# Layer-0 attention: moving the q and k head transposes from TensorE/PSUM/ScalarE to VectorE 32×32 block transposes

A Trainium2 kernel in raw Bass, reviewed for correctness before it was run.

## The reference

~~~python
import jax, jax.numpy as jnp
from jax import lax
import numpy as np
D_MODEL = 2048
BATCH = 1
SEQ = 256
DEPTH = 2
N_MIXERS = 2
N_HEADS = 16
HEAD_DIM = D_MODEL // N_HEADS
ATTN_WIDTH = N_HEADS * HEAD_DIM
MOBA_BLOCK = 256
MOBA_TOPK = 3
Q_CHUNK = 8
ROPE_THETA = 10000.0
CONV_WIDTH = D_MODEL
CONV_K = 31
RMS_EPS = 1e-6
LN_EPS = 1e-5
NEG = -1e30
N_ATTN_LAYERS = (DEPTH + 1) // 2
N_CONV_LAYERS = DEPTH // 2
kernel_name = "hybrid_moba_conformer_sandwich"
def rms_norm(x, g):
    xf = x.astype(jnp.float32)
    y = xf * lax.rsqrt(jnp.mean(xf * xf, axis=-1, keepdims=True) + RMS_EPS)
    return (y * g.astype(jnp.float32)).astype(x.dtype)
def layer_norm(x, g, b):
    xf = x.astype(jnp.float32)
    mu = jnp.mean(xf, axis=-1, keepdims=True)
    var = jnp.mean(jnp.square(xf - mu), axis=-1, keepdims=True)
    y = (xf - mu) * lax.rsqrt(var + LN_EPS)
    return (y * g.astype(jnp.float32) + b.astype(jnp.float32)).astype(x.dtype)
def apply_rope(t):
    s, d = t.shape[2], t.shape[3]
    half = d // 2
    inv_freq = 1.0 / (ROPE_THETA ** (jnp.arange(half, dtype=jnp.float32) * 2.0 / d))
    ang = jnp.arange(s, dtype=jnp.float32)[:, None] * inv_freq[None, :]
    cos, sin = jnp.cos(ang), jnp.sin(ang)
    tf = t.astype(jnp.float32)
    t1, t2 = tf[..., :half], tf[..., half:]
    return jnp.concatenate([t1 * cos - t2 * sin, t2 * cos + t1 * sin], axis=-1).astype(t.dtype)
def moba_attention(q, k, v):
    b, h, s, d = q.shape
    nb = -(-s // MOBA_BLOCK)
    pad = nb * MOBA_BLOCK - s
    kp = jnp.pad(k, ((0, 0), (0, 0), (0, pad), (0, 0)))
    vp = jnp.pad(v, ((0, 0), (0, 0), (0, pad), (0, 0)))
    k_blk = kp.reshape(b, h, nb, MOBA_BLOCK, d)
    v_blk = vp.reshape(b, h, nb, MOBA_BLOCK, d)
    k_mean = jnp.mean(k_blk.astype(jnp.float32), axis=3)
    scale = d ** -0.5
    q_blk = jnp.arange(s) // MOBA_BLOCK
    gate = jnp.einsum('bhsd,bhnd->bhsn', q.astype(jnp.float32), k_mean)
    past = jnp.arange(nb)[None, :] < q_blk[:, None]
    gate = jnp.where(past, gate, NEG)
    kk = min(MOBA_TOPK, nb)
    _, sel = lax.top_k(gate, kk)
    sel_valid = sel < q_blk[:, None]
    b_idx = jnp.arange(b)[:, None, None, None]
    h_idx = jnp.arange(h)[None, :, None, None]
    n_chunks = s // Q_CHUNK
    def chunk(c):
        start = c * Q_CHUNK
        qc = lax.dynamic_slice_in_dim(q, start, Q_CHUNK, axis=2)
        selc = lax.dynamic_slice_in_dim(sel, start, Q_CHUNK, axis=2)
        validc = lax.dynamic_slice_in_dim(sel_valid, start, Q_CHUNK, axis=2)
        j = start // MOBA_BLOCK
        k_own = lax.dynamic_index_in_dim(k_blk, j, axis=2, keepdims=False)
        v_own = lax.dynamic_index_in_dim(v_blk, j, axis=2, keepdims=False)
        k_sel = k_blk[b_idx, h_idx, selc]
        v_sel = v_blk[b_idx, h_idx, selc]
        s_own = jnp.einsum('bhqd,bhkd->bhqk', qc, k_own).astype(jnp.float32) * scale
        s_sel = jnp.einsum('bhqd,bhqnkd->bhqnk', qc, k_sel).astype(jnp.float32) * scale
        qpos = start + jnp.arange(Q_CHUNK)
        kpos = j * MOBA_BLOCK + jnp.arange(MOBA_BLOCK)
        s_own = jnp.where(kpos[None, :] <= qpos[:, None], s_own, NEG)
        s_sel = jnp.where(validc[..., None], s_sel, NEG)
        scores = jnp.concatenate(
            [s_own, s_sel.reshape(b, h, Q_CHUNK, kk * MOBA_BLOCK)], axis=-1)
        p = jax.nn.softmax(scores, axis=-1).astype(v.dtype)
        p_own = p[..., :MOBA_BLOCK]
        p_sel = p[..., MOBA_BLOCK:].reshape(b, h, Q_CHUNK, kk, MOBA_BLOCK)
        return (jnp.einsum('bhqk,bhkd->bhqd', p_own, v_own)
                + jnp.einsum('bhqnk,bhqnkd->bhqd', p_sel, v_sel))
    outs = lax.map(chunk, jnp.arange(n_chunks))
    return outs.transpose(1, 2, 0, 3, 4).reshape(b, h, s, d)
def moba_mixer(hn, w_in, w_out):
    b, s, _ = hn.shape
    proj = hn @ w_in
    q, k, v, z = jnp.split(proj, 4, axis=-1)
    to_heads = lambda t: t.reshape(b, s, N_HEADS, HEAD_DIM).transpose(0, 2, 1, 3)
    q, k, v = apply_rope(to_heads(q)), apply_rope(to_heads(k)), to_heads(v)
    o = moba_attention(q, k, v).transpose(0, 2, 1, 3).reshape(b, s, ATTN_WIDTH)
    return (o * jax.nn.silu(z)) @ w_out
def conformer_mixer(hn, w_in, b_in, w_dw, b_dw, ln_g, ln_b, w_out, b_out):
    proj = hn @ w_in
    ab = proj[..., :2 * CONV_WIDTH] + b_in
    z = proj[..., 2 * CONV_WIDTH:]
    a, g = jnp.split(ab, 2, axis=-1)
    u = a * jax.nn.sigmoid(g)
    u = lax.conv_general_dilated(
        u, w_dw[:, None, :].astype(u.dtype), window_strides=(1,),
        padding=((CONV_K - 1, 0),), dimension_numbers=('NWC', 'WIO', 'NWC'),
        feature_group_count=CONV_WIDTH) + b_dw
    u = jax.nn.silu(layer_norm(u, ln_g, ln_b))
    return (u * jax.nn.silu(z)) @ w_out + b_out
def setup_inputs(seed: int = 0) -> dict:
    key = jax.random.key(seed)
    ks = jax.random.split(key, 16)
    f32 = jnp.float32
    nrm = lambda k, shape, scale: jax.random.normal(k, shape, f32) * scale
    return {
        "x": nrm(ks[0], (BATCH, SEQ, D_MODEL), 1.0),
        "pre_norm_g": 1.0 + nrm(ks[1], (DEPTH, D_MODEL), 0.05),
        "post_norm_g": 1.0 + nrm(ks[2], (DEPTH, D_MODEL), 0.05),
        "attn_w_in": nrm(ks[3], (N_ATTN_LAYERS, D_MODEL, 4 * ATTN_WIDTH), D_MODEL ** -0.5),
        "attn_w_out": nrm(ks[4], (N_ATTN_LAYERS, ATTN_WIDTH, D_MODEL), ATTN_WIDTH ** -0.5),
        "conv_w_in": nrm(ks[5], (N_CONV_LAYERS, D_MODEL, 3 * CONV_WIDTH), D_MODEL ** -0.5),
        "conv_b_in": nrm(ks[6], (N_CONV_LAYERS, 2 * CONV_WIDTH), 0.02),
        "conv_w_dw": nrm(ks[7], (N_CONV_LAYERS, CONV_K, CONV_WIDTH), CONV_K ** -0.5),
        "conv_b_dw": nrm(ks[8], (N_CONV_LAYERS, CONV_WIDTH), 0.02),
        "conv_ln_g": 1.0 + nrm(ks[9], (N_CONV_LAYERS, CONV_WIDTH), 0.05),
        "conv_ln_b": nrm(ks[10], (N_CONV_LAYERS, CONV_WIDTH), 0.02),
        "conv_w_out": nrm(ks[11], (N_CONV_LAYERS, CONV_WIDTH, D_MODEL), CONV_WIDTH ** -0.5),
        "conv_b_out": nrm(ks[12], (N_CONV_LAYERS, D_MODEL), 0.02),
    }
def reference(x, pre_norm_g, post_norm_g, attn_w_in, attn_w_out, conv_w_in, conv_b_in,
              conv_w_dw, conv_b_dw, conv_ln_g, conv_ln_b, conv_w_out, conv_b_out):
    for i in range(DEPTH):
        hn = rms_norm(x, pre_norm_g[i])
        li = i // N_MIXERS
        if i % N_MIXERS == 0:
            y = moba_mixer(hn, attn_w_in[li], attn_w_out[li])
        else:
            y = conformer_mixer(hn, conv_w_in[li], conv_b_in[li], conv_w_dw[li], conv_b_dw[li],
                                conv_ln_g[li], conv_ln_b[li], conv_w_out[li], conv_b_out[li])
        x = x + rms_norm(y, post_norm_g[i])
    return x
_drawn_inputs = setup_inputs
def setup_inputs(seed=0):
    import zlib
    import numpy as np
    out = dict(_drawn_inputs(seed))
    spreads = {}
    factors = {'conv_b_in': 4.332, 'conv_ln_b': 4.847}
    for name, (base, spread) in spreads.items():
        noise = np.random.default_rng([zlib.crc32(name.encode()), seed]).standard_normal(out[name].shape)
        drawn = base * np.exp(spread * noise) if base else spread * noise
        out[name] = __import__('jax').numpy.asarray(drawn.astype(out[name].dtype))
    for name, factor in factors.items():
        out[name] = (out[name] * factor).astype(out[name].dtype)
    return out
~~~

## The kernel before

This version passed the check below.

Parts that the change does not touch are left out, as marked.

~~~python
import numpy as np
from contextlib import ExitStack
import concourse.bass as bass
from concourse import mybir
P = 128
SEQ = 256
D = 2048
MT = SEQ // P
KT = D // P
NCOL = 512
SL_K = 2
SLICES = KT // SL_K
RING = 4
LOADS = 4
G = 4
NG = D // NCOL
HALF = 64
TAPS = 31
PAD = TAPS - 1
UW = PAD + SEQ
SCALE = float(P) ** -0.5
RMS_EPS = 1e-6
LN_EPS = 1e-5
S_QKVZ = 0
S_OUT0 = S_QKVZ + 4 * NG * SLICES
S_AG = S_OUT0 + NG * SLICES
S_Z = S_AG + 2 * NG * SLICES
S_OUT1 = S_Z + NG * SLICES
V_PRE0, V_PRE1, V_BA, V_BG, V_BDW, V_LNG, V_LNB = range(0, 7 * KT, KT)
NPRE = 2 * KT
NVEC = 5 * KT
ROOT_AT = 27
STAT_AT = 25
GATE_AT = (26, 28, 30)
ROWS_AT = (7, 9, 11, 23)
LEAD = 2
SPLIT_AFTER = ((), (), (2,), (3,), (4, 5), (6,), (7, 8), (9,))
FINE = 2
SQUARES_AFTER = (1, 2, 3, 5)
STAGED = 4
OUT_PARTS = ([slice(c, c + NCOL) for c in range(0, D, NCOL)],
             [slice(0, 768), slice(768, 1408), slice(1408, 1792), slice(1792, D)])
DW_ROWS = TAPS * KT // 4
def build(nc, x, pre_g, post_g, w_in0, w_out0, w_in1, b_in, w_dw, b_dw, ln_g, ln_b, w_out1, b_out,
          rope_cos, rope_sin, identity, causal, out):
    f32, f32r = mybir.dt.float32, mybir.dt.float32r
    ALU, ACT, AX = mybir.AluOpType, mybir.ActivationFunctionType, mybir.AxisListType
    ctx = ExitStack()
    with ctx:
        def sem(name):
            return ctx.enter_context(nc.semaphore(name))
        arena = ctx.enter_context(nc.sbuf_tensor("arena", [P, 207 * 256], f32))
        KB = 1024
        base = nc.sbuf_base - 207 * KB
        def at(name, offset, shape, dt=f32):
            size = 4
            for n in shape[1:]:
                size *= n
            if dt == mybir.dt.bfloat16:
                size //= 2
            assert offset + size <= 207 * KB, name
            return nc.alloc_sbuf_tensor_at(name, shape, dt, offset=base + offset)
        raw = at("raw", 0, [P, LOADS, 4, NCOL])
        w_hi = at("w_hi", 32 * KB, [P, RING, SL_K, NCOL], f32r)
        w_lo = at("w_lo", 48 * KB, [P, RING, SL_K, NCOL], f32r)
        xrow = at("xrow", 64 * KB, [P, MT, D])
        A = 80 * KB
        xT_hi = at("xT_hi", A, [P, KT, SEQ], f32r)
        xT_lo = at("xT_lo", A + 16 * KB, [P, KT, SEQ], f32r)
        gpost0 = at("gpost0", A, [P, D])
        B = 112 * KB
        uT_hi = at("uT_hi", B, [P, KT, SEQ], f32r)
        uT_lo = at("uT_lo", B + 16 * KB, [P, KT, SEQ], f32r)
        c_row = at("c_row", B, [P, MT, D])
        z_row1 = at("z_row1", B + 16 * KB, [P, MT, D])
        y1 = at("y1", B, [P, MT, D])
        gpost1 = at("gpost1", B + 16 * KB, [P, D])
        bout = at("bout", B + 24 * KB, [P, D])
        Dr = 144 * KB
        q_row = at("q_row", Dr, [P, MT, NCOL])
        k_row = at("k_row", Dr + 4 * KB, [P, MT, NCOL])
        rope_t = at("rope_t", Dr + 8 * KB, [P, MT, NCOL])
        qT = at("qT", Dr + 12 * KB, [P, G, SEQ])
        kT = at("kT", Dr + 16 * KB, [P, G, SEQ])
        probs = at("probs", Dr + 20 * KB, [P, G, 3 * P])
        junk0 = at("junk0", Dr + 12 * KB, [P, NCOL])
# ... lines 87 to 94 left out
        C = 176 * KB
# ... lines 96 to 128 left out
        acc = ctx.enter_context(nc.psum_tensor("acc", [P, 2, MT, NCOL], f32))
        X = [ctx.enter_context(nc.psum_tensor(f"X{i}", [P, NCOL], f32)) for i in range(4)]
        raw_ready = [sem(f"raw_ready{i}") for i in range(LOADS)]
        hi_ready = [sem(f"hi_ready{i}") for i in range(RING)]
        lo_ready = [sem(f"lo_ready{i}") for i in range(RING)]
        w_used = [sem(f"w_used{i}") for i in range(RING)]
        first_hi = [sem(f"first_hi{i}") for i in range(RING)]
        first_lo = [sem(f"first_lo{i}") for i in range(RING)]
        first_used = [sem(f"first_used{i}") for i in range(RING)]
        rows_out = sem("rows_out")
        acc_read = sem("acc_read")
        tile_in = [sem(f"tile_in{i}") for i in range(2 * FINE - 1)]
        half_in = sem("half_in")
        x_in = [sem(f"x_in{i}") for i in range(6)]
        tile_xhi, tile_xlo = sem("tile_xhi"), sem("tile_xlo")
        tile_whi, tile_wlo = sem("tile_whi"), sem("tile_wlo")
        tile_T = sem("tile_T")
        ident_in = sem("ident_in")
        pre_in = sem("pre_in")
        vec_in = sem("vec_in")
        dw_in = sem("dw_in")
        rope_in = sem("rope_in")
        gpost0_in = sem("gpost0_in")
        bcast1_in = sem("bcast1_in")
        vec_T = sem("vec_T")
        vec_ready = sem("vec_ready")
        const_set = sem("const_set")
        xT_done = sem("xT_done")
        xhi_ready = sem("xhi_ready")
        xlo_ready = sem("xlo_ready")
        ssq_ready = sem("ssq_ready")
        ms_ready = sem("ms_ready")
        rms_ready = sem("rms_ready")
        rope_step = sem("rope_step")
        qT_done, kT_done = sem("qT_done"), sem("kT_done")
        qT_ready, kT_ready = sem("qT_ready"), sem("kT_ready")
        s_done = sem("s_done")
        max_ready = sem("max_ready")
        negmax_ready = sem("negmax_ready")
        p_ready = sem("p_ready")
        pT_done = sem("pT_done")
        pT_ready = sem("pT_ready")
        inv_ready = sem("inv_ready")
        pv_done = sem("pv_done")
        u_ready = sem("u_ready")
        uT_done = sem("uT_done")
        uhi_ready, ulo_ready = sem("uhi_ready"), sem("ulo_ready")
        sum_ready = sem("sum_ready")
        x1_ready = [sem("x1_ready0"), sem("x1_ready1")]
        agT_done = sem("agT_done")
        sig_ready = sem("sig_ready")
        pad_set = sem("pad_set")
        gated = sem("gated")
        conv_step = sem("conv_step")
        conv_done = sem("conv_done")
        masked = sem("masked")
        cR_done = sem("cR_done")
        c_ready = sem("c_ready")
        bn_ready = sem("bn_ready")
        mv_ready = sem("mv_ready")
        var_ready = sem("var_ready")
        rstd_ready = sem("rstd_ready")
        stat_ready = sem("stat_ready")
        centred = sem("centred")
        norm_ready = sem("norm_ready")
        zT_done = sem("zT_done")
        silu_ready = sem("silu_ready")
        t_ready = sem("t_ready")
        vhi_ready, vlo_ready = sem("vhi_ready"), sem("vlo_ready")
# ... lines 198 to 207 left out
        def rounds(first, it, per, s):
            in_loop = first == S_AG and not isinstance(it, int)
            shift = RING if in_loop or first + s >= S_AG + RING else 0
            return it * (per // RING) + (first + s - shift) // RING + 1
# ... lines 212 to 229 left out
        def _(sp):
            def load(first, it, per, j, w, col):
                u = first // 2 + j
                slot = u % LOADS
                if first or not isinstance(it, int) or it or j >= LOADS:
                    for i in (0, 1):
                        sp.wait_ge(lo_ready[(2 * u + i) % RING],
# ... lines 237 to 242 left out
            def x_load(first, last):
                c = slice(first * SEQ, (last + 1) * SEQ)
                sp.dma_start(xrow[:, :, c], xv[:, :, c]).then_inc(x_in[x_chunk(first)], 16)
            def w_load(n, first, last, done):
                k = 2 * SL_K * n
                sp.dma_start(raw[:, n, first:last + 1], wv[:, k + first:k + last + 1, 0:NCOL]).then_inc(done, 16)
            x_load(0, 0)
            w_load(0, 0, 0, tile_in[0])
# ... lines 251 to 281 left out
            def pair_load(i, j):
                    u = S_AG // 2 + j
                    for r in (0, 1):
                        old = 2 * j + r - 2 * LOADS
                        if not isinstance(i, int):
                            sp.wait_ge(lo_ready[old % RING], rounds(S_AG, i, 16, old))
                        elif 0 <= old < RING:
# ... lines 289 to 320 left out
        def _(pe):
# ... lines 322 to 331 left out
            def slice_products(first, it, per, s, hi, lo):
# ... lines 333 to 344 left out
                last.then_inc(w_used[slot], 1)
            def pair_T(rows, bank, tile):
                for i in range(2):
                    for m in range(MT):
# ... lines 349 to 365 left out
            def input_T(layer, h):
# ... lines 367 to 382 left out
                else:
                    pair_T(xrow, X[h % 4], 2 * h).then_inc(xT_done, 1)
            def staged_products(h):
                slot = h % RING
# ... lines 387 to 400 left out
                slot = t // 2
                n = t // 2 + 1
                passes = [(xT_hi, w_hi, (of_tile(t, tile_xhi, xhi_ready, n), of_tile(t, tile_whi, hi_ready[slot], 1))),
                          (xT_lo, w_hi, (of_tile(t, tile_xlo, xlo_ready, n),)),
                          (xT_hi, w_lo, (of_tile(t, tile_wlo, lo_ready[slot], 1),))]
                for p, (xs, ws, needs) in enumerate(passes):
                    for which, count in needs:
                        pe.wait_ge(which, count)
                    for m in range(MT):
                        last = nc.tensor.matmul(acc[:, 0, m], xs[:, t, m * P:(m + 1) * P], ws[:, slot, t % 2],
                                                start=(t == 0 and p == 0), stop=False)
                if t % 2:
                    last.then_inc(w_used[slot], 1)
            def first_block():
                tile_products(0)
                input_T(0, 1)
                tile_products(1)
                tile_products(2)
                input_T(0, 2)
                tile_products(3)
                input_T(0, 3)
                for h in range(FINE, SLICES):
                    if h < STAGED:
                        staged_products(h)
                    else:
                        pe.wait_ge(xlo_ready, h + 1)
                        slice_products(S_QKVZ, 0, 32, h, xT_hi, xT_lo)
                    if h + 2 < SLICES:
                        input_T(0, h + 2)
            def keep_clock(n):
                for _ in range(n):
                    nc.tensor.matmul(acc[:, 0, 0], idle[:], idle[:].rearrange("p (o c) -> p o c", o=1)
                                     .to_broadcast([P, NCOL // P, P]), start=True, stop=True)
            pe.wait_ge(const_set, 1)
            keep_clock(8)
            pe.wait_ge(ident_in, 16)
            pe.wait_ge(pre_in, 16)
            nc.tensor.transpose(X[3][:, 0:NPRE], pre_rows[:], ident[0:NPRE, 0:NPRE]).then_inc(vec_T, 1)
            input_T(0, 0)
            first_block()
            def scores(g, h):
                s = X[h]
                nc.tensor.matmul(s[:, P:2 * P], qT[:, h, P:SEQ], kT[:, h, 0:P], start=True, stop=True)
                nc.tensor.matmul(s[:, 0:P], qT[:, h, 0:P], kT[:, h, 0:P], start=True, stop=True)
                nc.tensor.matmul(s[:, 2 * P:3 * P], qT[:, h, P:SEQ], kT[:, h, P:SEQ], start=True, stop=True
                                 ).then_inc(s_done, 1)
            def probs_T(g, h):
                pe.wait_ge(p_ready, G * g + h + 1)
                for i in range(3):
                    last = nc.tensor.transpose(X[h][:, i * P:(i + 1) * P], probs[:, h, i * P:(i + 1) * P], ident[:])
                last.then_inc(pT_done, 1)
            def values(g):
                pe.wait_ge(pT_ready, G * (g + 1))
                pe.wait_ge(rows_out, 4 * g + 3)
                for h in range(G):
                    c = slice(h * P, (h + 1) * P)
                    nc.tensor.matmul(X[0][:, c], pT[:, h, 0:P], v_row[:, 0, c], start=True, stop=True)
                    nc.tensor.matmul(X[1][:, c], pT[:, h, P:2 * P], v_row[:, 0, c], start=True, stop=False)
                    last = nc.tensor.matmul(X[1][:, c], pT[:, h, 2 * P:3 * P], v_row[:, 1, c],
                                            start=False, stop=True)
                last.then_inc(pv_done, 1)
            def gated_T(g):
                pe.wait_ge(u_ready, g + 1)
                pair_T(u_row, X[2], 0)
                pair_T(u_row, X[3], 2).then_inc(uT_done, 1)
            def group(g, first):
                for s in range(SLICES if first else 0, 4 * SLICES):
                    if s % SLICES == 0 and not (first and s < 2 * SLICES):
                        pe.wait_ge(rows_out, 4 * g + s // SLICES - 1)
                    slice_products(S_QKVZ, g, 32, s, xT_hi, xT_lo)
                    if s == 3 and not first:
                        gated_T(g - 1)
                    if s == 9 and first:
                        pe.wait_ge(vec_in, 16 * 4)
                        nc.tensor.transpose(X[1][:, 0:NVEC], vec_rows[:], ident[0:NVEC, 0:NVEC])
                        pe.wait_ge(dw_in, 16)
                        for q in range(4):
                            last = nc.tensor.transpose(X[0][:, q * DW_ROWS:(q + 1) * DW_ROWS], dw_rows[:, q, :],
                                                       ident[0:DW_ROWS, 0:DW_ROWS])
                        last.then_inc(vec_T, 1)
                    if s == 14:
                        pe.wait_ge(rope_step, 6 * g + 3)
                        if first:
                            pe.wait_ge(vec_ready, 2)
                        else:
                            pe.wait_ge(u_ready, g)
                        pair_T(q_row, X[0], 0)
                        pair_T(q_row, X[1], 2).then_inc(qT_done, 1)
                    if s == 20:
                        pe.wait_ge(rope_step, 6 * g + 6)
                        if not first:
                            pe.wait_ge(ulo_ready, g)
                        pair_T(k_row, X[2], 0)
                        pair_T(k_row, X[3], 2).then_inc(kT_done, 1)
                    if s == 22:
                        pe.wait_ge(qT_ready, g + 1)
                        pe.wait_ge(kT_ready, g + 1)
                        for h in range(G):
                            scores(g, h)
                    if s in (26, 27):
                        for h in (0, 1) if s == 26 else (2, 3):
                            probs_T(g, h)
                    if s == 30:
                        values(g)
            group(0, True)
            with pe.Fori(1, NG) as g:
                group(g, False)
            for s in range(4 * SLICES):
                if s % SLICES == 0:
                    acc_free(16 + s // SLICES)
                if s % 2 == 0 and s < SLICES:
                    pe.wait_ge(ulo_ready, s // 2 + 1)
                if s < 4 * SLICES - RING:
                    slice_products(S_OUT0, 0, 0, s, uT_hi, uT_lo)
                if s == 3:
                    gated_T(NG - 1)
            last_slices = range(4 * SLICES - RING, 4 * SLICES)
            for s in last_slices:
                pe.wait_ge(lo_ready[s % RING], rounds(S_OUT0, 0, 0, s))
                last = row_products(S_OUT0, s, 0, uT_hi, uT_lo)
            last.then_inc(row0_done, 1)
            for s in last_slices:
                if s == last_slices[-1]:
                    pe.wait_ge(ulo_ready, NG)
                    row_T(0, 0)
                    row_T(1, 0)
                row_products(S_OUT0, s, 1, uT_hi, uT_lo).then_inc(w_used[s % RING], 1)
            acc_free(20)
            def first_rows(h, m):
# ... lines 530 to 555 left out
            def conv_input_pair(h, buf, first):
                pe.wait_ge(rows_out, 20 + h + 1)
                if not first:
                    pe.wait_ge(sig_ready, h)
                pair_T(ag_row[:, buf], X[0], 0)
                pair_T(ag_row[:, buf], X[1], 2).then_inc(agT_done, 1)
            def two_blocks(i, first):
                for s in range(SLICES if first else 0, 2 * SLICES):
# ... lines 564 to 568 left out
                    slice_products(S_AG, i, 16, s, xT_hi, xT_lo)
                    if s == 1 and not first:
                        conv_input_pair(2 * i - 1, 1, False)
                    if s == 9:
# ... lines 573 to 595 left out
            def gate_T(n):
# ... lines 597 to 599 left out
                for b in range(2):
                    last = pair_T(z_row1, X[2 + b], 4 * n + 2 * b)
                last.then_inc(zT_done, 1)
            for s in range(4 * SLICES):
# ... lines 604 to 639 left out
        def _(act):
            def high(first, it, per, s):
# ... lines 642 to 648 left out
                if apart(first, it, s):
                    nc.scalar.activation(w_first[s][0][:], raw[:, u % LOADS, 2 * half:2 * half + 2], ACT.Copy
                                         ).then_inc(first_hi[s], 1)
                    return
                if first or not isinstance(it, int) or it or s >= RING:
                    act.wait_ge(w_used[slot], rounds(first, it, per, s) - 1)
                nc.scalar.activation(w_hi[:, slot], raw[:, u % LOADS, 2 * half:2 * half + 2], ACT.Copy
                                     ).then_inc(hi_ready[slot], 1)
            def block_rows(first, it, per, s, dst, scale, func=ACT.Copy):
                act.wait_ge(w_used[RING - 1], rounds(first, it, per, s))
                par = ((first + s) // SLICES) % 2
                for m in range(MT):
                    last = nc.scalar.activation(dst[:, m], acc[:, par, m], func, scale=scale[:, m:m + 1])
                last.then_inc(rows_out, 1)
            def row_high(h, m):
# ... lines 664 to 666 left out
                for c in range(2):
                    t = 2 * h + c
                    last = nc.scalar.activation(
                        xT_hi[:, t, m * P:(m + 1) * P], X[h % 4][:, c * SEQ + m * P:c * SEQ + (m + 1) * P], ACT.Copy,
                        scale=vec[:, V_PRE1 + t:V_PRE1 + t + 1])
                last.then_inc(xhi_ready, 1)
            def input_high(layer, n, vcol):
                act.wait_ge(xT_done, units(n, 1) if layer else n + 1)
                for c in range(2):
                    t = 2 * n + c
                    last = nc.scalar.activation(
                        xT_hi[:, t], X[n % 4][:, c * SEQ:(c + 1) * SEQ], ACT.Copy,
                        scale=vec[:, vcol + t:vcol + t + 1])
                last.then_inc(xhi_ready, 1)
            def squares(junk, row, m, n, before):
                if before:
                    act.wait_ge(ssq_ready, before)
                nc.scalar.activation(junk, row, ACT.Square, accum_out=ssq[:, m, n:n + 1]).then_inc(ssq_ready, 1)
            act.dma_start(pre_rows[:], pre_g.rearrange("l (t c) -> (l t) c", c=P)).then_inc(pre_in, 16)
            act.dma_start(ident[:], identity).then_inc(ident_in, 16)
            act.wait_ge(vec_T, 1)
            nc.scalar.activation(vec[:, 0:NPRE], X[3][:, 0:NPRE], ACT.Copy).then_inc(vec_ready, 1)
            act.wait_ge(vec_ready, 1)
            def input_squares(junk, n, m, before):
# ... lines 691 to 694 left out
            def tile_high(t):
                h, c = t // 2, t % 2
                if t:
                    ready, n = of_tile(t, tile_T, xT_done, h + 1)
                    act.wait_ge(ready, n)
                    nc.scalar.activation(xT_hi[:, t], X[t][:, 0:SEQ], ACT.Copy,
                                         scale=vec[:, V_PRE0 + t:V_PRE0 + t + 1]
                                         ).then_inc(xhi_ready if c else tile_xhi, 1)
                if t == 2 * FINE - 1:
                    act.wait_ge(raw_ready[0], 16)
                else:
                    act.wait_ge(tile_in[t], 16)
                nc.scalar.activation(w_hi[:, h, c], raw[:, 0, t], ACT.Copy
                                     ).then_inc(hi_ready[h] if c else tile_whi, 1)
            for h in range(SLICES):
# ... lines 710 to 723 left out
            def heads_high(g):
                act.wait_ge(uT_done, g + 1)
                for b in range(2):
                    last = nc.scalar.activation(uT_hi[:, bass.ds(g * 4 + 2 * b, 2)], X[2 + b][:], ACT.Copy)
                last.then_inc(uhi_ready, 1)
            def group_end(s, g):
                if s == 3:
                    if not (isinstance(g, int) and g == 0):
                        act.wait_ge(u_ready, g)
                    block_rows(S_QKVZ, g, 32, 31, z_row, rms[0], ACT.Silu)
                if s == 7:
                    heads_high(g)
            def exponentials(g, h, first):
                if h == 0 and not first:
                    act.wait_ge(pT_done, G * g)
                act.wait_ge(negmax_ready, G * g + h + 1)
                for m in range(MT):
                    c = slice(0, P) if m == 0 else slice(P, 3 * P)
                    last = nc.scalar.activation(probs[:, h, c], X[h][:, c], ACT.Exp, bias=neg_max[:, h, m:m + 1],
                                                scale=SCALE, accum_out=row_sum[:, h, m:m + 1])
                last.then_inc(p_ready, 1)
            def group(g, first):
                for s in range(SLICES + LEAD if first else 0, 4 * SLICES):
                    high(S_QKVZ, g, 32, s)
                    if not first:
                        group_end(s, g - 1)
                    if s == 12 and first:
                        act.wait_ge(vec_T, 2)
                        nc.scalar.activation(vec[:, NPRE:NPRE + NVEC], X[1][:, 0:NVEC], ACT.Copy)
                        nc.scalar.activation(taps[:], X[0][:, 0:TAPS * KT], ACT.Copy).then_inc(vec_ready, 1)
                    if s == 11:
                        if first:
                            act.wait_ge(rms_ready, 1)
                        block_rows(S_QKVZ, g, 32, 7, q_row, rms[0])
                    if s == 18:
                        act.wait_ge(qT_done, g + 1)
                        for b in range(2):
                            last = nc.scalar.activation(qT[:, 2 * b:2 * b + 2], X[b][:], ACT.Copy)
                        last.then_inc(qT_ready, 1)
                    if s == 19:
                        block_rows(S_QKVZ, g, 32, 15, k_row, rms[0])
                    if s == 24:
                        act.wait_ge(kT_done, g + 1)
                        for b in range(2):
                            last = nc.scalar.activation(kT[:, 2 * b:2 * b + 2], X[2 + b][:], ACT.Copy)
                        last.then_inc(kT_ready, 1)
                    if s == 27:
                        if not first:
                            act.wait_ge(pv_done, g)
                        block_rows(S_QKVZ, g, 32, 23, v_row, rms[0])
                    if s in (26, 27, 28, 29):
                        exponentials(g, s - 26, first)
            group(0, True)
            with act.Fori(1, NG) as g:
                group(g, False)
            def out0_squares(n):
                for m in range(MT):
                    if n == NG - 1 and m == 0:
                        act.wait_ge(row0_done, 1)
                    else:
                        act.wait_ge(w_used[RING - 1], rounds(S_OUT0, 0, 0, 8 * n + 7))
                    squares(junk1[:], acc[:, n % 2, m], m, n, 8 + MT * n + m)
                    if n == NG - 1 and m == 0:
                        row_high(0, 0)
                        row_high(1, 0)
                act.wait_ge(ssq_ready, 8 + MT * (n + 1))
                act.sem_inc(rows_out, 1)
            for s in range(4 * SLICES):
                high(S_OUT0, 0, 0, s)
                group_end(s, NG - 1)
                if s % SLICES == 3 and s > SLICES:
                    out0_squares(s // SLICES - 1)
                if s > 4 * SLICES - RING:
                    high(S_AG, 0, 16, s - (4 * SLICES - RING + 1))
            high(S_AG, 0, 16, RING - 1)
            out0_squares(NG - 1)
            def row_squares(n, m):
                act.wait_ge(x1_ready[m], 2 * n + 2)
                input_squares(junk2[:], n, m, 16 + NG * m + n)
            row_high(2, 0)
# ... lines 804 to 826 left out
            def conv_input_parts(h, buf, first):
                act.wait_ge(agT_done, h + 1)
                if not first:
                    act.wait_ge(gated, h - 1)
                for c in range(2):
# ... lines 832 to 838 left out
            def two_blocks(i, first):
                for s in range(SLICES + LEAD if first else 0, 2 * SLICES):
                    high(S_AG, i, 16, s)
                    if s == 3 and not first:
                        block_rows(S_AG, i - 1, 16, 15, ag_row[:, 1], rms[2])
                    if s == 5 and not first:
                        conv_input_parts(2 * i - 1, 1, False)
                    if s == 11:
# ... lines 847 to 862 left out
            def final_high(n):
                act.wait_ge(t_ready, n + 1)
                nc.scalar.activation(vT_hi[:, 4 * n:4 * n + 4], cT[:, 4 * n:4 * n + 4], ACT.Copy).then_inc(vhi_ready, 1)
            for s in range(4 * SLICES):
                high(S_Z, 0, 0, s)
# ... lines 868 to 874 left out
                for j in range(NG - 1):
                    for m in range(MT):
                        if s == ROWS_AT[j] + 3:
                            act.wait_ge(cR_done, MT * j + m + 1)
                            nc.scalar.activation(c_row[:, m, j * NCOL:(j + 1) * NCOL], X[3 - 3 * m][:], ACT.Copy
                                                 ).then_inc(c_ready, 1)
                if s in (30, 31):
# ... lines 882 to 898 left out
        def _(dve):
# ... lines 900 to 951 left out
                                        ).then_inc(lo_ready[h] if c else tile_wlo, 1)
            for h in range(SLICES):
                if h < FINE:
                    tile_low(2 * h)
                    tile_low(2 * h + 1)
                else:
                    input_low(0, h, V_PRE0)
                for s in SPLIT_AFTER[h]:
                    low(S_QKVZ, 0, 32, s)
            dve.wait_ge(rope_in, 48)
            mean_of_parts(8, 1)
            def gate_outputs(g):
                dve.wait_ge(pv_done, g + 1)
                dve.wait_ge(rows_out, 4 * (g + 1))
                dve.wait_ge(inv_ready, g + 1)
                for m in range(MT):
                    for h in range(G):
                        c = slice(h * P, (h + 1) * P)
                        last = nc.vector.scalar_tensor_tensor(
                            out=u_row[:, m, c], in0=X[m][:, c], scalar=inv_sum[:, h, m:m + 1], in1=z_row[:, m, c],
                            op0=ALU.mult, op1=ALU.mult)
                last.then_inc(u_ready, 1)
            def heads_low(g):
                dve.wait_ge(uhi_ready, g + 1)
                for b in range(2):
                    t = bass.ds(g * 4 + 2 * b, 2)
                    last = nc.vector.tensor_tensor(uT_lo[:, t], X[2 + b][:].rearrange("p (t r) -> p t r", t=2),
                                                   uT_hi[:, t].bitcast(f32), ALU.subtract)
                last.then_inc(ulo_ready, 1)
            def group_end(s, g):
                if s == 4:
                    gate_outputs(g)
                if s == 7:
                    heads_low(g)
            def maxima(g, h):
                dve.wait_ge(s_done, G * g + h + 1)
                diagonal = X[h][:].rearrange("p (i t k) -> p i t k", i=2, t=2)[:, :, 0]
                nc.vector.tensor_tensor(diagonal, diagonal, mask[:].rearrange("p (i k) -> p i k", i=1)
                                        .to_broadcast([P, 2, P]), ALU.add).then_inc(masked, 1)
                dve.wait_ge(masked, G * g + h + 1)
                nc.vector.reduce_max(row_max[:, h, 0:1], X[h][:, 0:P], AX.X)
                nc.vector.reduce_max(row_max[:, h, 1:2], X[h][:, P:3 * P], AX.X).then_inc(max_ready, 1)
                dve.wait_ge(max_ready, G * g + h + 1)
                nc.vector.tensor_scalar(neg_max[:, h], row_max[:, h], -SCALE, None, ALU.mult
                                        ).then_inc(negmax_ready, 1)
            def group(g, first):
                for s in range(SLICES + LEAD if first else 0, 4 * SLICES):
                    low(S_QKVZ, g, 32, s)
                    if not first:
                        group_end(s, g - 1)
                    if s in (26, 27):
                        for h in (0, 1) if s == 26 else (2, 3):
                            maxima(g, h)
                    if s in (30, 31):
                        for h in (0, 1) if s == 30 else (2, 3):
                            dve.wait_ge(pT_done, G * g + h + 1)
                            nc.vector.tensor_copy(pT[:, h], X[h][:, 0:3 * P]).then_inc(pT_ready, 1)
                    if s == 31:
                        dve.wait_ge(p_ready, G * g + 4)
                        nc.vector.reciprocal(small[:, 44:52], small[:, 36:44]).then_inc(inv_ready, 1)
            group(0, True)
            with dve.Fori(1, NG) as g:
                group(g, False)
            def out0_rows(n, ms=(0, 1)):
                if n == 0:
                    dve.wait_ge(gpost0_in, 16)
                for m in ms:
                    dve.wait_ge(ssq_ready, 8 + MT * n + m + 1)
                    c = slice(n * NCOL, (n + 1) * NCOL)
                    last = nc.vector.tensor_tensor(y0[:, m, c], acc[:, n % 2, m], gpost0[:, c], ALU.mult)
                    if m == 1:
                        last.then_inc(acc_read, 1)
            for s in range(4 * SLICES):
                low(S_OUT0, 0, 0, s)
                group_end(s, NG - 1)
                if s % SLICES == 3 and s > SLICES:
                    out0_rows(s // SLICES - 1)
                if s > 4 * SLICES - RING:
                    low(S_AG, 0, 16, s - (4 * SLICES - RING + 1))
            low(S_AG, 0, 16, RING - 1)
            def mean_but_last(ready, count):
                dve.wait_ge(ssq_ready, ready)
                nc.vector.reduce_sum(mean_sum, ssq[:, :, 0:NG - 1], AX.X).then_inc(sum_ready, 1)
                dve.wait_ge(sum_ready, count)
                nc.vector.tensor_scalar(mean_part, mean_sum, 1.0 / D, RMS_EPS, ALU.mult, ALU.add
# ... lines 1037 to 1042 left out
            mean_but_last(14, 2)
            def residual(c, r, y, done):
                for m in range(MT):
                    last = nc.vector.scalar_tensor_tensor(
                        out=xrow[:, m, c], in0=y[:, m, c], scalar=rms[r][:, m:m + 1], in1=xrow[:, m, c],
                        op0=ALU.mult, op1=ALU.add)
                last.then_inc(done, 1)
            def row_mean(m):
                dve.wait_ge(ssq_ready, 15 + m)
# ... lines 1052 to 1208 left out
        def _(pool):
            nc.gpsimd.memset(idle[:], 0.0).then_inc(const_set, 1)
            nc.gpsimd.memset(m_half, -0.5).then_inc(const_set, 1)
            pool.wait_ge(const_set, 2)
            def inverse_root(out_, in_, power, ready, count, done):
                pool.wait_ge(ready, count)
                nc.gpsimd.tensor_tensor(out_, in_, power, ALU.pow).then_inc(done, 1)
            inverse_root(rms[0], mean_sq, m_half, ms_ready, 1, rms_ready)
            pool.wait_ge(rope_in, 48)
            def rotate(row, block_no, steps):
                pool.wait_ge(rows_out, block_no)
                for m in range(MT):
                    v = row[:, m].rearrange("p (h d) -> p h d", h=G)
                    t = rope_t[:, m].rearrange("p (h d) -> p h d", h=G)
                    for a in range(2):
                        o = slice(a * HALF, (a + 1) * HALF)
                        w = slice((1 - a) * HALF, (2 - a) * HALF)
                        last = nc.gpsimd.tensor_tensor(
                            t[:, :, o], v[:, :, w], sin_t[:, m:m + 1, o].to_broadcast([P, G, HALF]), ALU.mult)
                last.then_inc(rope_step, 1)
                pool.wait_ge(rope_step, steps + 1)
                for m in range(MT):
                    v = row[:, m].rearrange("p (h d) -> p h d", h=G)
                    last = nc.gpsimd.tensor_tensor(v, v, cos_t[:, m:m + 1, :].to_broadcast([P, G, P]), ALU.mult)
                last.then_inc(rope_step, 1)
                pool.wait_ge(rope_step, steps + 2)
                last = nc.gpsimd.tensor_tensor(row[:], row[:], rope_t[:], ALU.add)
                last.then_inc(rope_step, 1)
            with pool.Fori(0, NG) as g:
                rotate(q_row, 4 * g + 1, 6 * g)
                rotate(k_row, 4 * g + 2, 6 * g + 3)
            def low(first, it, per, s):
                u = first // 2 + s // 2
# ... lines 1242 to 1264 left out
_ROPE_THETA = 10000.0
def kernel(x, pre_norm_g, post_norm_g, attn_w_in, attn_w_out, conv_w_in, conv_b_in, conv_w_dw, conv_b_dw,
# ... lines 1267 to 1281 left out
    for name, value in ins.items():
        a = np.ascontiguousarray(value)
        arrays[f"in_{name}"] = a
        args[name] = nc.dram_tensor(f"in_{name}", a.shape, mybir.dt.from_np(a.dtype), kind="ExternalInput").ap()
    args["out"] = nc.dram_tensor("out", (1, SEQ, D), mybir.dt.float32, kind="ExternalOutput").ap()
# ... lines 1287 to 1290 left out
~~~

## The change

The rotated q and k rows used to be turned by TensorE into the X banks and copied to `qT` and `kT` by ScalarE. This version turns them on VectorE, from SBUF to SBUF, in 32×32 blocks placed by source and destination quadrant. That frees TensorE, ScalarE and the X banks in the middle of each head group. Each turn is split over two slice steps so that the weight splitting on VectorE keeps flowing, and one clock-warming matmul is dropped.

~~~diff
--- before.py
+++ after.py
@@ -39,8 +39,9 @@
 SQUARES_AFTER = (1, 2, 3, 5)
 STAGED = 4
 OUT_PARTS = ([slice(c, c + NCOL) for c in range(0, D, NCOL)],
              [slice(0, 768), slice(768, 1408), slice(1408, 1792), slice(1792, D)])
+BLK = 32
 DW_ROWS = TAPS * KT // 4
 def build(nc, x, pre_g, post_g, w_in0, w_out0, w_in1, b_in, w_dw, b_dw, ln_g, ln_b, w_out1, b_out,
           rope_cos, rope_sin, identity, causal, out):
     f32, f32r = mybir.dt.float32, mybir.dt.float32r
@@ -159,9 +160,8 @@
         ssq_ready = sem("ssq_ready")
         ms_ready = sem("ms_ready")
         rms_ready = sem("rms_ready")
         rope_step = sem("rope_step")
-        qT_done, kT_done = sem("qT_done"), sem("kT_done")
         qT_ready, kT_ready = sem("qT_ready"), sem("kT_ready")
         s_done = sem("s_done")
         max_ready = sem("max_ready")
         negmax_ready = sem("negmax_ready")
@@ -431,9 +431,9 @@
                 for _ in range(n):
                     nc.tensor.matmul(acc[:, 0, 0], idle[:], idle[:].rearrange("p (o c) -> p o c", o=1)
                                      .to_broadcast([P, NCOL // P, P]), start=True, stop=True)
             pe.wait_ge(const_set, 1)
-            keep_clock(8)
+            keep_clock(7)
             pe.wait_ge(ident_in, 16)
             pe.wait_ge(pre_in, 16)
             nc.tensor.transpose(X[3][:, 0:NPRE], pre_rows[:], ident[0:NPRE, 0:NPRE]).then_inc(vec_T, 1)
             input_T(0, 0)
@@ -477,23 +477,13 @@
                         for q in range(4):
                             last = nc.tensor.transpose(X[0][:, q * DW_ROWS:(q + 1) * DW_ROWS], dw_rows[:, q, :],
                                                        ident[0:DW_ROWS, 0:DW_ROWS])
                         last.then_inc(vec_T, 1)
-                    if s == 14:
-                        pe.wait_ge(rope_step, 6 * g + 3)
+                    if s == 22:
                         if first:
                             pe.wait_ge(vec_ready, 2)
                         else:
-                            pe.wait_ge(u_ready, g)
-                        pair_T(q_row, X[0], 0)
-                        pair_T(q_row, X[1], 2).then_inc(qT_done, 1)
-                    if s == 20:
-                        pe.wait_ge(rope_step, 6 * g + 6)
-                        if not first:
                             pe.wait_ge(ulo_ready, g)
-                        pair_T(k_row, X[2], 0)
-                        pair_T(k_row, X[3], 2).then_inc(kT_done, 1)
-                    if s == 22:
                         pe.wait_ge(qT_ready, g + 1)
                         pe.wait_ge(kT_ready, g + 1)
                         for h in range(G):
                             scores(g, h)
@@ -754,20 +744,10 @@
                     if s == 11:
                         if first:
                             act.wait_ge(rms_ready, 1)
                         block_rows(S_QKVZ, g, 32, 7, q_row, rms[0])
-                    if s == 18:
-                        act.wait_ge(qT_done, g + 1)
-                        for b in range(2):
-                            last = nc.scalar.activation(qT[:, 2 * b:2 * b + 2], X[b][:], ACT.Copy)
-                        last.then_inc(qT_ready, 1)
                     if s == 19:
                         block_rows(S_QKVZ, g, 32, 15, k_row, rms[0])
-                    if s == 24:
-                        act.wait_ge(kT_done, g + 1)
-                        for b in range(2):
-                            last = nc.scalar.activation(kT[:, 2 * b:2 * b + 2], X[2 + b][:], ACT.Copy)
-                        last.then_inc(kT_ready, 1)
                     if s == 27:
                         if not first:
                             act.wait_ge(pv_done, g)
                         block_rows(S_QKVZ, g, 32, 23, v_row, rms[0])
@@ -982,8 +962,18 @@
                 if s == 4:
                     gate_outputs(g)
                 if s == 7:
                     heads_low(g)
+            def turn(dst, row, quadrants, done):
+                for a in quadrants:
+                    for b in range(4):
+                        last = nc.vector.transpose(
+                            dst[b * BLK:(b + 1) * BLK].rearrange("p h (m c) -> p m h c", m=MT)
+                            [:, :, :, a * BLK:(a + 1) * BLK],
+                            row[a * BLK:(a + 1) * BLK].rearrange("p m (h c) -> p m h c", h=G)
+                            [:, :, :, b * BLK:(b + 1) * BLK])
+                if a == 3:
+                    last.then_inc(done, 1)
             def maxima(g, h):
                 dve.wait_ge(s_done, G * g + h + 1)
                 diagonal = X[h][:].rearrange("p (i t k) -> p i t k", i=2, t=2)[:, :, 0]
                 nc.vector.tensor_tensor(diagonal, diagonal, mask[:].rearrange("p (i k) -> p i k", i=1)
@@ -998,8 +988,18 @@
                 for s in range(SLICES + LEAD if first else 0, 4 * SLICES):
                     low(S_QKVZ, g, 32, s)
                     if not first:
                         group_end(s, g - 1)
+                    if s in (15, 16):
+                        if s == 15:
+                            dve.wait_ge(rope_step, 6 * g + 3)
+                            if not first:
+                                dve.wait_ge(s_done, G * g)
+                        turn(qT, q_row, (0, 1) if s == 15 else (2, 3), qT_ready)
+                    if s in (23, 24):
+                        if s == 23:
+                            dve.wait_ge(rope_step, 6 * g + 6)
+                        turn(kT, k_row, (0, 1) if s == 23 else (2, 3), kT_ready)
                     if s in (26, 27):
                         for h in (0, 1) if s == 26 else (2, 3):
                             maxima(g, h)
                     if s in (30, 31):
~~~

## The check

The check is the build for the chip, then a run in the instruction-level simulator with its race detector on. The run must end, and the outputs must be finite and agree with the reference within bounds. The ways it can end:

A. it passes
B. a data race: two accesses to the same memory (SBUF, PSUM or DRAM) that nothing orders, a PSUM bank conflict among them
C. a semaphore race: a wait that different increments can meet, or an increment or clear that is not ordered with a wait and can change what the wait sees
D. deadlock or hang: instructions wait on each other for ever, whether the build finds the cycle, the simulator stops, or the run times out
E. NaN or inf turns up in an output or on the way
F. wrong values: finite, but they differ from the reference by more than the check allows
G. a read of memory that was never written or still holds another tile's data, or an access out of bounds
H. the build refuses the kernel: no space, an operand or instruction that the hardware rules do not allow, or a check of the builder such as low-precision accumulation
I. the chip stops the program with an error

## The review, before the run

**Layout of `turn`.** The source view is `[32, m, h, 32]` from partitions `a*32`. The destination view is `[32, m, h, 32]` on partitions `b*32`, with columns `m*128 + a*32 ..` of head h. Transposing each block gives `qT[b*32+j, h, m*128+a*32+i] = row[a*32+i, m, h*128+b*32+j]`, which is what `scores` reads. Quadrants (0,1) and then (2,3), each with four values of b, make 16 blocks that cover all of `dst`. Both views have three free dimensions in the same order (m, h, c). The Trainium skill's VectorE page describes the transpose as 32×32 blocks only, and the explicit block placement respects that. There is one tensor input, so the rule on two inputs in different quadrants does not apply. Values are moved unchanged in fp32.

**Counts.** `if a == 3: last.then_inc(done, 1)` fires once per trip, on the second call. PE waits `qT_ready, g + 1` and `kT_ready, g + 1`. The first group starts at s=10, so it includes 15, 16, 23 and 24. The `rope_step` waits of 6g+3 and 6g+6 match three increments per `rotate`. `s_done` rises by 4 a trip, so `G * g` is right.

**`q_row` and `k_row`.** Pool's final add increments `rope_step` before VectorE reads. ACT rewrites `q_row` at s=11 of trip g+1, after `w_used` of slice 7 of that trip. PE reaches that slice only after waiting on both ready semaphores at s=22 of trip g. `k_row` is covered in the same way through slice 15.

**`qT` and `kT`.** PE's reads in trip g−1 end before `s_done` reaches 4g, and VectorE waits for that before the first rewrite. The `kT` rewrite comes later on the same queue. `junk0` shares `qT`'s address and is written by ACT. VectorE reaches trip 0's turn through `rope_step` ← `rows_out` ← ACT, which runs after all the input squares. `mean_of_parts(8, 1)` also consumes those squares.

**X banks, where a wait was merged.** `scores` now writes X[0..3] with only `ulo_ready >= g` or `vec_ready >= 2` ahead of the ready waits.
- X[0] and X[1] were last read by `gate_outputs(g-1)`. PE already waits `u_ready >= g` inside `gated_T(g - 1)` at s=3, and `ulo_ready` follows it.
- X[2] and X[3] are read by `heads_high` and then `heads_low`, which increments `ulo_ready`.
- The probability reads of trip g−1 are closed by `pT_ready` in `values`.
- In trip 0, ACT's reads of X[0] and X[1] are closed by `vec_ready` 2. The input reads are closed by PE's wait on `xlo_ready` up to 8 in `first_block`.

**Deadlock.** At s=15 VectorE has issued `low(15)`. Pool needs only `rows_out` 4g+1, which ACT gives at s=11 after slice 7. At s=23 Pool needs 4g+2, given at s=19 after slice 15. PE stops after slice 22 until `kT_ready`. VectorE must pass `low(23)` and `low(24)`, which with RING=4 need slices 19 and 20 used; both are done. ACT no longer waits at s=18 or s=24, so `high(24)` is free to run. The cost is a possible stall, with no cycle.

**Other points.** `qT_done` and `kT_done` are deleted together with their visible users. `keep_clock(7)` only shortens a warm-up whose result is overwritten by the later `start=True`. VectorE completes in order, and existing code already relies on `last.then_inc` in the same way.

**Least trust.** The place is `nc.vector.transpose` itself: fp32, a 4-D view, 32 partitions, and input and output in different quadrants. The builder's rules for it are not in view, and nothing visible in the old kernel used it. Address aliases in the omitted lines are a smaller doubt. Later users of that region should follow PE's group work, which now follows the turns.

Chances: A 82%, B 5%, C 1%, D 2%, E 1%, F 3%, G 1%, H 5%, I 0%.

Forecast: A

## The result

The version failed with a data race.

~~~text
RaceCondition: Single-core race (core 0)
WRITE(rope_t_65) without proper synchronization with prior op READ(rope_t_65) which is Pool instruction #15, but this WRITE is only synchronized with Pool instructions through #14.
Prior Instruction I-6483 :  PL TensorTensor wait:S[rope_step]>=R[Pool_tmp_6480] out=[dt.float32@q_row_63_set:[[1024, 128], [1, 1024]]] in=[dt.float32@q_row_63_set:[[1024, 128], [1, 1024]], dt.float32@rope_t_65_set:[[1024, 128], [1, 1024]]] op=AluOpType.add  update:S[rope_step]++1
Current Instruction I-6487 :  PL TensorTensor wait:S[rows_out]>=R[Pool_tmp_6484] out=[dt.float32@rope_t_65_set:[[1024, 128], [128, 4], [1, 64]]] in=[dt.float32@k_row_64_set+64:[[1024, 128], [128, 4], [1, 64]], dt.float32@sin_t_90_set:[[256, 128], [0, 4], [1, 64]]] op=AluOpType.mult 
~~~

## The repair

A later version passed the same check. Against the failing version:

~~~diff
--- before.py
+++ after.py
@@ -1230,18 +1230,19 @@
                 for m in range(MT):
                     v = row[:, m].rearrange("p (h d) -> p h d", h=G)
                     last = nc.gpsimd.tensor_tensor(v, v, cos_t[:, m:m + 1, :].to_broadcast([P, G, P]), ALU.mult)
                 last.then_inc(rope_step, 1)
                 pool.wait_ge(rope_step, steps + 2)
                 last = nc.gpsimd.tensor_tensor(row[:], row[:], rope_t[:], ALU.add)
                 last.then_inc(rope_step, 1)
             with pool.Fori(0, NG) as g:
                 rotate(q_row, 4 * g + 1, 6 * g)
+                pool.wait_ge(rope_step, 6 * g + 3)
                 rotate(k_row, 4 * g + 2, 6 * g + 3)
             def low(first, it, per, s):
                 u = first // 2 + s // 2
                 slot = s % RING
                 half = s % 2
                 pool.wait_ge(hi_ready[slot], rounds(first, it, per, s))
                 nc.gpsimd.tensor_tensor(w_lo[:, slot], raw[:, u % LOADS, 2 * half:2 * half + 2],
                                         w_hi[:, slot].bitcast(f32), ALU.subtract).then_inc(lo_ready[slot], 1)
             for m in range(MT):
~~~

## Why

The memory is `rope_t`, the scratch tile that both calls of `rotate` share. `rotate(q_row, ...)` ends with `last = nc.gpsimd.tensor_tensor(row[:], row[:], rope_t[:], ALU.add)`, which reads all of it. `rotate(k_row, ...)` begins with sine products that overwrite it.

The message names these two instructions. I-6483 is the add into `q_row` that reads `rope_t`. I-6487 reads `k_row` from element 64 and writes `rope_t` from element 0. That is the first product of the second call, with m = 0 and a = 0. It is a write after a read, both on Pool.

Pool instructions in program order did not count as ordered for the check. `rotate` itself waits on `rope_step` between its own steps. The add's wait, `rope_step >= steps + 2`, is met by the cosine multiply just before it. This fits "only synchronized with Pool instructions through #14", if #14 is that multiply; the numbering itself is not printed.

The first product of the k call waits only on `pool.wait_ge(rows_out, block_no)`, with block_no = 4g + 2. ACT makes that increment at s=19, in `block_rows(S_QKVZ, g, 32, 15, k_row, rms[0])`.

**Before the change** this increment implied that the add had finished, by two routes:
- PE ran `pe.wait_ge(rope_step, 6 * g + 3)` at the end of step s=14, before slice 15. `block_rows` waits on `w_used[RING - 1]` for slice 15, since 15 % 4 = 3.
- PE then sent `qT_done`. ACT waited on it at s=18, before its increment at s=19.

So the chain was add, `rope_step`, PE, ACT, `rows_out`, Pool. No printed line said that it protected `rope_t`.

**The change** deletes both links. The wait for 6g + 3 moves to VectorE at s=15, after `low(S_QKVZ, g, 32, s)` for that step. Slice 15 needs only splits issued by then. From slice 16 on, PE needs splits that VectorE issues after that wait, but ACT's s=19 needs nothing from PE past slice 15: `high` for slice 19 reuses the slot of slice 15, and `block_rows` waits for slice 15. ACT can therefore raise `rows_out` to 4g + 2 with the add still pending. The k call's first product is then tied to nothing that follows the add.

The other reuse, the k call's add against the q call of the next trip, is still ordered. VectorE waits for 6g + 6 at s=23 and then raises `kT_ready`. PE waits for that at s=22 of the same trip, before it can run slices 0 to 7 of the next one. ACT needs slice 7 of that next trip before it increments `rows_out` for the next q block.

**The repair** is one line, `pool.wait_ge(rope_step, 6 * g + 3)`, between the two calls. Each trip gives six increments of `rope_step`, and the add gives number 6g + 3, so the wait is met only once the add has completed. It removes the fault by placing a real completion edge between the read and the overwrite, rather than only quieting the check. It waits on an increment that Pool has already issued, so it closes no cycle. The repair has no other lines.

The VectorE transposes, the merged X-bank waits and `keep_clock(7)` are untouched, and the later version passes with them. The run does not show whether stale or overwritten data would have appeared; the check objected to the missing order itself.

## On a chip

Probably little or no harm, though nothing shown measures this pair. The Trainium skill's GPSIMD Engine Reference says each Q7 core serves its own 16 partitions and starts the next instruction once its share of the last is done. The danger it reports is reading partitions that a different core wrote, whereas here the read and the overwrite of `rope_t` touch the same partitions and hence the same core.

## The review in hindsight

The review forecast A and gave B 5%. It went through `q_row`, `k_row`, `qT`, `kT` and the X banks, but never `rope_t`, which both calls of `rotate` write and read.

It held the decisive facts in its deadlock paragraph: "At s=23 Pool needs 4g+2, given at s=19 after slice 15" and "ACT no longer waits at s=18 or s=24, so `high(24)` is free to run." It read the lost waits as fewer chances to block. It did not ask what else those waits had ordered.

The sentence "`qT_done` and `kT_done` are deleted together with their visible users" is true, but it covers the instructions that name the semaphores and not what their chains ordered further on. The printed code was enough. `rotate` is called twice with one `rope_t`, the second call's first product waits only on `rows_out`, and the wait for 6g + 3 had just left PE's s=14.

The review placed least trust in `nc.vector.transpose`; the repaired version passed with those transposes unchanged.

## What to carry to other kernels

When a change deletes or moves a wait, follow the old chain to its end and list every buffer it ordered, including scratch tiles on engines the change does not edit. Here the order between two Pool instructions ran through a wait on PE and a later increment from ACT. For a scratch tile shared by two calls on one engine, find the wait that covers the last read of the first call before the first write of the second. If that order exists only through other engines, state it with a direct wait, as the repair does.
